# A change to a kernel

A Trainium2 kernel in raw Bass for eight cores. Each change is traced through the code before it is run; then its result is given, and at the end why.

## The inputs

From the reference program:

~~~python
D_MODEL = 1024
BATCH = 8
SEQ = 2048
DEPTH = 1
DEC_BATCH = 128
DEC_SEQ = 4
PAST_LEN = 16384
PAGE_SIZE = 128
N_META = 16
POOL_WINDOWS = (2, 4, 8, 16)
N_POOL_GROUPS = len(POOL_WINDOWS)
POOL_W = D_MODEL // 2
POOL_GC = POOL_W // N_POOL_GROUPS
POOL_BUF = max(POOL_WINDOWS) - 1
CONV_W = D_MODEL - POOL_W
CONV_HEADS = 4
CONV_K = 3
CONV_BUF = CONV_K - 1
MIX_W = POOL_W + CONV_W
IN_W = POOL_W + 3 * CONV_W
D_FF = 4 * D_MODEL
EPS = 1e-6
kernel_name = "hymba_pool_shortconv_decode_step"
def setup_inputs(seed: int = 0) -> dict:
    key = jax.random.key(seed)
    ks = jax.random.split(key, 16)
    f32 = jnp.float32
    n = lambda k, s, sc: jax.random.normal(k, s, f32) * sc
    return {
        "x_prompt": n(ks[0], (BATCH, SEQ, D_MODEL), 1.0),
        "x_sample": n(ks[1], (DEC_BATCH, DEC_SEQ, D_MODEL), 1.0),
        "state_pool": n(ks[2], (DEPTH, DEC_BATCH, POOL_BUF, POOL_W), 1.0),
        "state_conv": n(ks[3], (DEPTH, DEC_BATCH, CONV_BUF, CONV_W), 1.0),
        "meta_tokens": n(ks[4], (N_META, D_MODEL), 1.0),
        "norm1_g": 1.0 + n(ks[5], (DEPTH, D_MODEL), 0.05),
        "w_in": n(ks[6], (DEPTH, D_MODEL, IN_W), D_MODEL ** -0.5),
        "pool_w": n(ks[7], (DEPTH, N_POOL_GROUPS, POOL_GC, POOL_GC), POOL_GC ** -0.5),
        "pool_scale": 1.0 + n(ks[8], (DEPTH, POOL_W), 0.1),
        "conv_w": n(ks[9], (DEPTH, CONV_K, CONV_W), CONV_K ** -0.5),
        "w_out": n(ks[10], (DEPTH, MIX_W, D_MODEL), MIX_W ** -0.5),
        "norm2_g": 1.0 + n(ks[11], (DEPTH, D_MODEL), 0.05),
        "w1": n(ks[12], (DEPTH, D_MODEL, D_FF), D_MODEL ** -0.5),
        "w2": n(ks[13], (DEPTH, D_FF, D_MODEL), D_FF ** -0.5),
        "final_g": 1.0 + n(ks[14], (D_MODEL,), 0.05),
    }
~~~

## The kernel

This version passes the check below. Parts that the changes do not touch are left out, as marked.

~~~python
import contextlib
import numpy as np
import concourse.bass as bass
import concourse.mybir as mybir
from concourse.bass_utils import run_bass_kernel_spmd
F32 = mybir.dt.float32
BF16 = mybir.dt.bfloat16
U8 = mybir.dt.uint8
ALU = mybir.AluOpType
AF = mybir.ActivationFunctionType
N_CORES = 8
D = 1024
# ... lines 13 to 18 left out
POOL_WIN = (2, 4, 8, 16)
PROMPT_COLS = (448, 464, 464, 448, 224)
NG = len(PROMPT_COLS)
LAST = NG - 1
SKIP = tuple(NMETA if g == 0 else 0 for g in range(NG))
CSKIP = tuple(NMETA - 2 if g == 0 else 0 for g in range(NG))
# ... lines 25 to 27 left out
NB = max(N_IN)
H = 16
UL = H + max(PROMPT_COLS)
NBLK = 4
NSTEP = NBLK * NG
# ... lines 33 to 37 left out
class Engine:
    def __init__(self, queue):
        self.queue = queue
        self.passed = {}
    def wait_ge(self, sem, count):
        if count > self.passed.get(id(sem), 0):
            self.queue.wait_ge(sem, count)
            self.passed[id(sem)] = count
def build_nc():
    nc = bass.Bass("TRN2", target_bir_lowering=False)
    def din(name, shape):
        return nc.dram_tensor(name, list(shape), F32, kind="ExternalInput").ap()
    def dout(name, shape):
        return nc.dram_tensor(name, list(shape), F32, kind="ExternalOutput").ap()
# ... lines 52 to 95 left out
    ONES = carve(128 * 2, BF16)
# ... lines 97 to 138 left out
    A2 = [carve(8 * NB * 2, BF16, "p (c n) -> p c n", c=8, at=o) for o in A2_OFF]
    MD1_OFF = MD_OFF + 8 * NB * 2
    WS1 = [{j: wtile(R2 + (3 * u + q) * 2048) for q, j in enumerate((1, 2, 4))} for u in range(2)]
    SPLIT = [carve(2 * 256 * 2, BF16, "p (k f) -> p k f", k=2, at=o) for o in (R2 + 16384, MD1_OFF + 6144)]
    WS2 = [{1: wtile(R2 + 12288), 2: wtile(R2 + 14336), 4: wtile(MD1_OFF)}, {1: wtile(MD1_OFF + 2048), 2: wtile(MD1_OFF + 4096)}]
    assert R2 + 16384 + 1024 <= A2_OFF[0] and MD1_OFF + 6144 + 1024 <= CV_OFF
    HALF = 4 * (NB // 2) * 2
    ASUM_OFF, XSUM_OFF, RT_OFF = CV_OFF, CV_OFF + 3 * HALF, CV_OFF + 6 * HALF
    RT = [carve(NB * 4, F32, at=RT_OFF + j * NB * 4) for j in range(4)]
    assert RT_OFF + 4 * NB * 4 <= cur[0]
    RB = [carve(2 * NB * 4, F32, "p (t n) -> p t n", t=2, at=MD1_OFF + i * 2 * NB * 4) for i in range(2)]
    S3L = [[wtile(R0 + (2 * layer + u) * 2048) for u in range(2)] for layer in range(2)]
    RBL = [carve(2 * NB * 4, F32, "p (t n) -> p t n", t=2, at=R0 + 8192 + i * 2 * NB * 4) for i in range(2)]
    SQL = [carve(2 * NB * 4, F32, "p (t n) -> p t n", t=2, at=H2_OFF[0] + i * 2 * NB * 4) for i in range(2)]
    ACCL = carve(2 * NB * 4, F32, "p (t n) -> p t n", t=2, at=H2_OFF[1])
    HIL, LOL = (carve(NB * 2, BF16, at=H2_OFF[1] + 2 * NB * 4 + i * NB * 2) for i in range(2))
    RSL = carve(NB * 4, F32, at=H2_OFF[1] + 2 * NB * 4 + 2 * NB * 2)
    assert 4 * NB * 4 <= 8 * N_IN[0] * 2 and 4 * NB * 4 <= 8 * N_IN[1] * 2
    HIN, LON = (carve(NB * 2, BF16, at=R0 + 8192 + i * NB * 2) for i in range(2))
    RSN = carve(NB * 4, F32, at=R0 + 8192 + 2 * NB * 2)
    def squares(v):
        n = M_OUT[v % 5]
        at = [H2_OFF[0], H2_OFF[0] + 2 * NB * 4, H2_OFF[1], H2_OFF[1] + 2 * NB * 4]
        if v == 11:
            at = [H2_OFF[2], at[2], H2_OFF[2] + 2 * NB * 4, at[3]]
        return [carve(2 * n * 4, F32, "p (t n) -> p t n", t=2, at=o) for o in at]
    TSQ = carve(2 * M_OUT[LAST] * 4, F32, "p (t n) -> p t n", t=2, at=RT_OFF)
    OUT = [carve(8 * TM * 4, F32, "p (k n) -> p k n", k=8, at=H2_OFF[2 + i]) for i in range(2)]
    WIN0K = WIN[0].rearrange("p c k e -> p (c k e)").rearrange("p (k c e) -> p k c e", k=8, c=4)
    SQ4 = (SQ[0], SQ[1], ACC, CV0)
    psall = nc.alloc_psum_tensor("psall", [128, 4096], F32).ap()
    PSP = [psall[:, i * 1024:(i + 1) * 1024].rearrange("p (t n) -> p t n", t=2) for i in range(4)]
    def ubuf(g):
        return U1 if g == 1 else UB
    def cvbuf(g, p):
        return CVL[:, 2 * p:2 * p + 2, :] if g == LAST else (CV0, CV1)[p]
    def xcols(g, k0, k1):
        return X[g][:, k0:k1, SKIP[g]:]
    def xhalves(g):
        h = M_OUT[g] // 2
        return [[H2[g][:, 4 * k:4 * k + 4, SKIP[g] + c * h:SKIP[g] + (c + 1) * h] for c in range(2)] for k in range(2)]
    def ahalves(i):
        h = M_OUT[i % NG] // 2
        return [[A2[i % 2][:, 4 * k:4 * k + 4, c * h:(c + 1) * h] for c in range(2)] for k in range(2)]
    def sums_at(off, g):
        h = M_OUT[g] // 2
        return [carve(4 * h * 2, BF16, "p (k n) -> p k n", k=4, at=off + j * 4 * h * 2) for j in range(4 if g == LAST else 3)]
    def xsums(i):
        t = sums_at(XSUM_OFF, i % NG)
        return {1: t[0], 2: t[1], 4: t[2], 3: t[3] if i % NG == LAST else xhalves(i % NG)[0][1]}
    def asums(i):
        t = sums_at(ASUM_OFF, i % NG)
        return {1: t[0], 2: t[1], 4: t[2], 3: ahalves(i)[0][1]}
    def w1q(b, u):
        return [[W1H[b % 2][h][:, 4 * k:4 * k + 4, 256 * u:256 * u + 256] for k in range(2)] for h in range(2)]
    def w2q(u):
        return [[W2B[:, 2 * h + u, 4 * k:4 * k + 4, :] for k in range(2)] for h in range(2)]
    def w1s(b, u, j):
        return [WS1[u][j] if j != 3 else w1q(b, u)[1][0] if b < NBLK - 1 else S3L[0][u]]
    def w2s(b, u, j):
        if j == 3:
            return [w2q(u)[1][0] if b < NBLK - 1 else S3L[1][u]]
        return SPLIT if (u, j) == (1, 4) else [WS2[u][j]]
    def rows(pieces, k):
        return pieces[0][:, k, :] if len(pieces) == 1 else pieces[k // 2][:, k % 2, :]
    def stats(v):
        if v in (10, 11):
            return squares(v)[1:], squares(v)[0], HIN, LON, RSN
        return (SQ, ACC, HI, LO, RS) if v < 10 else (SQL, ACCL, HIL, LOL, RSL)
    def square_at(v, j):
        sq, acc, hi, lo, rs = stats(v)
        return acc if j == 0 else sq[j - 1] if v in (10, 11) else sq[j % 2]
    def four(kind, i):
        return [(kind, i, p) for p in range(4)]
    def two(kind, g):
        return [(kind, g, p) for p in range(2)]
    ROUND = (two("u", 0) + two("u", 1) + two("c", 0) + two("h", 0) + [("c", 1, 0), ("b", 0, 0), ("c", 1, 1), ("b", 0, 1)] + two("h", 1) + four("o", 0)
             + two("b", 1) + four("o", 1) + two("u", 2) + two("c", 2) + two("h", 2) + two("b", 2) + two("u", 3) + two("c", 3) + two("h", 3) + two("b", 3)
             + four("o", 2) + two("u", 4) + two("c", 4) + two("h", 4) + four("o", 3) + two("b", 4) + four("f", 0) + four("o", 4) + four("f", 1))
    DORDER = {i: (0, 1, 2, 3) if i == 18 else (0, 2, 1, 3) for i in DOWN8}
    for i in range(NSTEP - 3):
        ROUND += [("D", i, u) for u in range(2)] if i in DOWN7 else [("d", i, p) for p in DORDER[i]]
        ROUND += [("U", i + 2, u) for u in range(2)]
# ... lines 222 to 228 stand in the diff
            lo, hi = (3 * p + 2, 3 * p) if uses // 2 % 2 == 0 else (3 * p, 3 * p + 2)
            uses += 1
# ... lines 231 to 237 stand in the diff
                BEFORE[unit + (first,)] = [held[q]] if q in held else []
                held[q] = unit + (first,)
            continue
        if kind == "d":
            q = DPLACE[g][DORDER[g].index(p)]
        elif kind == "f" and g in FPLACE:
            q = FPLACE[g][p]
        else:
            q, turn = turn % 3, turn + 1
        PLACE[unit] = q
        BEFORE[unit] = list(dict.fromkeys(held[j] for j in (2 * q, 2 * q + 1) if j in held))
        held[2 * q] = held[2 * q + 1] = unit
        reach[2 * q] = reach[2 * q + 1] = (TM if (kind, g) in (("f", NSTEP - 1), ("f", NSTEP)) else M_OUT[g % NG] if kind in "odf"
                                           else N_IN[g] - {"u": 0, "c": CSKIP[g], "h": CSKIP[g], "b": SKIP[g]}[kind])
    def pair(kind, g, p):
        return PLACE[kind, g, p]
    def bank(kind, i, u, first):
        return psall[:, 512 * BANKS[kind, i, u][first]:512 * BANKS[kind, i, u][first] + M_OUT[i % NG]]
    def ups(i):
        return 2 * sum(j < i for j in UP7)
    def downs(i):
        return 2 * sum(j < i for j in DOWN7)
    def plain(i):
        return 4 * sum(j < i for j in DOWN8)
    def relus(i):
        return 4 * (i - ups(i) // 2)
    def firsts(i):
        return 4 * (i - ups(i) // 2)
    def norm_src(v, k0, k1):
        return X[v][:, k0:k1, :] if v < 5 else xcols(v % 5, k0, k1)
    def norm_n(v):
        return N_IN[v] if v < 5 else M_OUT[v % 5]
    def norm_dst(v, k):
        g = v % 5
        return H2[g][:, k:k + 1, :] if v < 5 else H2[g][:, k:k + 1, SKIP[g]:] if v < 10 else xcols(g, k, k + 1)
    def norm_gain(v):
        return (g1T, g2T, fgT)[v // 5]
    def chain(v):
        return 5 * (v - 2)
    def taps(g):
        return 4 * min(g, 2) + 3 * max(g - 2, 0)
    def tail_pair(p):
        return PSP[(p + 1) % 2]
    def tail_squares(half, p):
        return (TSQ if p == 0 else SQL[p % 2])[:, :, half * TM:half * TM + TM]
    SQUARE_V = (0, 5, 76, 80)
    with contextlib.ExitStack() as st:
        def sem(name):
            return st.enter_context(nc.semaphore(name))
        cst_in, pwf_in, sp_in, sc_in = sem("cst_in"), sem("pwf_in"), sem("sp_in"), sem("sc_in")
        x_in = [[sem("x%d_%d_in" % (g, j)) for j in range(4)] if g < 2 else sem("x%d_in" % g) for g in range(NG)]
        win0_in = [sem("win0_%d_in" % j) for j in range(4)]
        win_in = [None] + [[sem("win%d_%d_in" % (q, c)) for c in range(4)] for q in range(1, 4)]
        wout_in = [sem("wout%d_in" % j) for j in range(2)]
        w1_in = [[sem("w1_%d_%d_in" % (i, h)) for h in range(2)] for i in range(2)]
        w2_in = [sem("w2_%d_in" % p) for p in range(4)]
        npp_out, nps_out, ncp_out, ncs_out, y_out = sem("npp_out"), sem("nps_out"), sem("ncp_out"), sem("ncs_out"), sem("y_out")
        ones_set, ones32_set, zero_set, psc_set = sem("ones_set"), sem("ones32_set"), sem("zero_set"), sem("psc_set")
        gained_v, gained_a, first_sq, first_sum = sem("gained_v"), sem("gained_a"), sem("first_sq"), sem("first_sum")
        cast_v, cast_a = sem("cast_v"), sem("cast_a")
        u_full, c_full, h_full, b_full, o_full = sem("u_full"), sem("c_full"), sem("h_full"), sem("b_full"), sem("o_full")
        f_full, d_full, t_full, stat_full, fold_full = sem("f_full"), sem("d_full"), sem("t_full"), sem("stat_full"), sem("fold_full")
        u_out_v, u_out_a, us_out, c_out_v, c_out_a, cs_out = sem("u_out_v"), sem("u_out_a"), sem("us_out"), sem("c_out_v"), sem("c_out_a"), sem("cs_out")
        u_taken = sem("u_taken")
        z_done, y_done, x_mixed, relu_done, x_added = sem("z_done"), sem("y_done"), sem("x_mixed"), sem("relu_done"), sem("x_added")
        squared_v, squared_a = sem("squared_v"), sem("squared_a")
        up_full, up_last_full, down_full, down_last_full = sem("up_full"), sem("up_last_full"), sem("down_full"), sem("down_last_full")
        down_added, down_last_added, taken, made = sem("down_added"), sem("down_last_added"), sem("taken"), sem("made")
        seeded = sem("seeded")
        rectified, raised = sem("rectified"), sem("raised")
        w1_sum, w1_diff, w2_sum, w2_diff = sem("w1_sum"), sem("w1_diff"), sem("w2_sum"), sem("w2_diff")
        x_sum, x_diff, a_sum = sem("x_sum"), sem("x_diff"), sem("a_sum")
        u_halo, scan0_done, scan_done, ws_kept, pool0_done, pool_done, spool = (sem("u_halo"), sem("scan0_done"), sem("scan_done"), sem("ws_kept"),
                                                                                 sem("pool0_done"), sem("pool_done"), sem("spool"))
        tap = [sem("tap%d" % c) for c in range(4)]
        stap = [sem("stap%d" % c) for c in range(4)]
        z_halo = [sem("z_halo%d" % c) for c in range(4)]
        pws_set, wout_folded = sem("pws_set"), sem("wout_folded")
        sq_done, sum_chain, hi_done, ln_done, rs_done, applied = sem("sq_done"), sem("sum_chain"), sem("hi_done"), sem("ln_done"), sem("rs_done"), sem("applied")
        t_added, t_sq, t_sum, t_gain_a, t_gain_p, t_ln, t_rs, t_scaled = (sem("t_added"), sem("t_sq"), sem("t_sum"), sem("t_gain_a"), sem("t_gain_p"),
# ... lines 318 to 340 left out
        def emptied(kind, g, p, first=0):
            if kind == "U":
                n = ups(g) + p + 1
                return built(n, 12) if first == 5 else lifted(n, 21 if first == 1 else 11)
            if kind == "D":
                return added(downs(g) + p + 1, {1: 4, 5: 3, 2: 2}[first])
            if kind == "u":
                return (u_out_v, p + 1) if g == 0 else (u_taken, p + 1) if g == 1 else (u_out_a, 2 * (g - 2) + p + 1) if g < LAST else (us_out, p + 1)
            if kind == "c":
                return (c_out_v, 2 * g + p + 1) if g < 2 else (c_out_a, 2 * (g - 2) + p + 1) if g < LAST else (cs_out, p + 1)
            if kind == "h":
                return z_done, 2 * g + p + 1
            if kind == "b":
                return y_done, 2 * g + p + 1
            if kind == "f":
                return relu_done, relus(g) + p + 1
            if kind == "d":
                return x_added, plain(g) + DORDER[g].index(p) + 1
            return x_mixed, 4 * g + p + 1
# ... lines 360 to 422 left out
        def _(queue):
            e = Engine(queue)
            def claim(kind, g, p):
                for before in BEFORE[kind, g, p]:
                    e.wait_ge(*emptied(*before))
                if kind == "d" and g == 5 and PLACE[kind, g, p] == 3:
                    e.wait_ge(applied, 64)
                return PSP[PLACE[kind, g, p]]
            def warm(n):
                for _ in range(n):
                    queue.matmul(out=PSP[2][:, 1, 0:128], lhsT=ONES, rhs=ONES, start=True, stop=True)
# ... lines 434 to 459 left out
            def stat(v):
                n = norm_n(v)
                sq, acc, hi, lo, rs = stats(v)
# ... lines 463 to 465 left out
                else:
                    e.wait_ge(applied, 8 * (v - 4) + 8)
                if v >= 10:
                    e.wait_ge(x_added, plain(16))
                queue.matmul(out=PSP[3][:, v % 2, 0:n], lhsT=ONES, rhs=hi[:, 0:n], start=True, stop=False)
                queue.matmul(out=PSP[3][:, v % 2, 0:n], lhsT=ONES, rhs=lo[:, 0:n], start=False, stop=True).then_inc(stat_full, 1)
            def fold(q):
                e.wait_ge(pws_set, q + 1)
                e.wait_ge(wout_in[0], 16)
                if q == 0:
                    e.wait_ge(rs_done, 4)
                else:
                    e.wait_ge(wout_folded, q)
                for t in range(2):
                    ins = queue.matmul(out=PSP[3][:, t, :], lhsT=PWS[:, q, :], rhs=WOUT[:, q, t * 512:(t + 1) * 512], start=True, stop=True)
                ins.then_inc(fold_full, 1)
            def in_proj(kind, g, p, full, fold_at=None, stat_at=None, sum_at=None):
                q = "uchb".index(kind)
                skip = {"u": 0, "c": CSKIP[g], "h": CSKIP[g], "b": SKIP[g]}[kind]
                n = N_IN[g] - skip
                ps = claim(kind, g, p)
                for t in range(2):
                    c = 2 * p + t
                    if q:
                        e.wait_ge(win_in[q][c], 16)
                    for k in range(8):
                        if stat_at is not None and stat_at[0:2] == (t, k):
                            stat(stat_at[2])
                        if sum_at == (t, k):
                            second_stat()
                        if g >= 2:
                            e.wait_ge(applied, 8 * (g - 2) + k + 1)
                        ins = queue.matmul(out=ps[:, t, 0:n], lhsT=WIN0K[:, k, c, :] if q == 0 else WIN[q][:, c, k, :], rhs=H2[g][:, k, skip:],
                                           start=(k == 0), stop=(k == 7))
                    if t == 0 and fold_at is not None:
                        fold(fold_at)
                ins.then_inc(full, 1)
            def mixed_chunk(g, k):
                if k == 0:
                    e.wait_ge(pool0_done, g + 1)
                    if g == LAST:
                        e.wait_ge(spool, 1)
                elif k < 4:
                    e.wait_ge(pool_done, 3 * g + k)
                    if g == LAST:
                        e.wait_ge(spool, (5, 10, 16)[k - 1])
                else:
                    e.wait_ge(y_done, 2 * g + (k - 4) // 2 + 1)
                if g == 0:
                    if k < 4:
                        e.wait_ge(wout_folded, k + 1)
                    else:
                        e.wait_ge(wout_in[1], 16)
            def out_proj(g, p, stat_at=None):
                n, m = M_OUT[g], MD[g % 2]
                order = (4, 5, 6, 7, 0, 1, 2, 3) if g == 0 else (4, 5, 0, 1, 2, 3, 6, 7)
                ps = claim("o", g, p)
                parts = (order[:6], order[6:]) if p == 0 else (order,)
                for part in parts:
                    for t in range(2):
                        d = 2 * p + t
                        for k in part:
                            if stat_at is not None and stat_at[0:2] == (t, k):
                                stat(stat_at[2])
                            mixed_chunk(g, k)
                            ins = queue.matmul(out=ps[:, t, 0:n], lhsT=WOUT[:, k, d * 128:(d + 1) * 128], rhs=m[:, k, 0:n],
                                               start=(k == order[0]), stop=(k == order[7]))
                ins.then_inc(o_full, 1)
            def up(i, p, stat_at=None):
                b, g = divmod(i, NG)
                n, h = M_OUT[g], p // 2
                ps = claim("f", i, p)
                e.wait_ge(w1_in[b % 2][h], 16 * (b // 2 + 1))
                for t in range(2):
                    f = 2 * (p % 2) + t
                    for k in range(8):
                        if stat_at is not None and stat_at[0:2] == (t, k):
                            stat(stat_at[2])
                        if b == 0:
                            e.wait_ge(applied, 8 * (3 + g) + k + 1)
# ... lines 546 to 551 stand in the diff
                    for k in range(4):
# ... lines 553 to 563 stand in the diff
                for h in range(2):
# ... lines 565 to 572 stand in the diff
                e.wait_ge(*w1_ready(b, u, 1))
                e.wait_ge(*x_ready(i, 1))
                product("U", i, u, 5, 5, w1s(b, u, 1), xs[1], up_full)
            def up_body(i, u, between=None):
                b, x, n = i // NG, xhalves(i % NG), ups(i) + u
                w, xs = w1q(b, u), xsums(i)
                e.wait_ge(*w1_ready(b, u, 2))
                e.wait_ge(*x_ready(i, 2))
                e.wait_ge(*took(n + 1, 1))
                product("U", i, u, 6, 1, w1s(b, u, 2), xs[2], up_full)
                product("U", i, u, 2, 2, [w[0][1]], x[1][0], up_full)
                if between is not None:
                    between()
                e.wait_ge(*w1_ready(b, u, 4))
                e.wait_ge(*took(n + 1, 5))
                product("U", i, u, 3, 5, w1s(b, u, 4), x[1][1], up_full)
                e.wait_ge(*w1_ready(b, u, 3))
                e.wait_ge(*x_ready(i, 3))
                e.wait_ge(*took(n + 1, 6))
                product("U", i, u, 7, 1, w1s(b, u, 3), xs[3], up_full)
            def up_last(i, u):
                b, n = i // NG, ups(i) + u
                e.wait_ge(*x_ready(i, 4))
                e.wait_ge(*built(n + 1, 22))
                product("U", i, u, 4, 1, [w1q(b, u)[1][1]], xsums(i)[4], up_last_full)
            def down_head(i, u):
                b, x = i // NG, ahalves(i)
                w, xs = w2q(u), asums(i)
                e.wait_ge(w2_in[u], 16 * (b + 1))
                e.wait_ge(w2_in[2 + u], 16 * (b + 1))
                for p in range(4):
# ... lines 604 to 611 stand in the diff
                e.wait_ge(*w2_ready(b, u, 1))
                e.wait_ge(*a_ready(i, 1))
                product("D", i, u, 5, 5, w2s(b, u, 1), xs[1], down_full)
            def down_body(i, u):
                b, x, n = i // NG, ahalves(i), downs(i) + u
                w, xs = w2q(u), asums(i)
                e.wait_ge(*w2_ready(b, u, 2))
                e.wait_ge(*a_ready(i, 2))
                e.wait_ge(seeded, n + 1)
                product("D", i, u, 6, 1, w2s(b, u, 2), xs[2], down_full)
                product("D", i, u, 2, 2, [w[0][1]], x[1][0], down_full)
                e.wait_ge(*w2_ready(b, u, 4))
                e.wait_ge(*added(n + 1, 5))
                product("D", i, u, 3, 5, w2s(b, u, 4), x[1][1], down_full)
                e.wait_ge(*w2_ready(b, u, 3))
                e.wait_ge(*a_ready(i, 3))
                e.wait_ge(*added(n + 1, 6))
                product("D", i, u, 7, 1, w2s(b, u, 3), xs[3], down_full)
            def down_last(i, u):
                n = downs(i) + u
                e.wait_ge(*a_ready(i, 4))
                e.wait_ge(*added(n + 1, 7))
                product("D", i, u, 4, 1, [w2q(u)[1][1]], asums(i)[4], down_last_full)
            def down(i, p, last=None):
                b, g = divmod(i, NG)
                n = M_OUT[g]
                ps = claim("d", i, p)
                e.wait_ge(w2_in[p], 16 * (b + 1))
                for t in range(2):
                    for f in range(8):
                        hidden(e, i, f // 2)
                        ins = queue.matmul(out=ps[:, t, 0:n], lhsT=W2B[:, p, f, t * 128:(t + 1) * 128], rhs=A2[i % 2][:, f, 0:n],
                                           start=(f == 0), stop=(f == 7))
# ... lines 645 to 650 stand in the diff
                for t in range(2):
                    f = 2 * (p % 2) + t
                    for k in range(8):
                        ins = queue.matmul(out=ps[:, t, 0:TM], lhsT=W1H[1][h][:, k, f * 128:(f + 1) * 128], rhs=H2[LAST][:, k, lo:lo + TM],
                                           start=(k == 0), stop=(k == 7))
                ins.then_inc(f_full, 1)
            def tail_down(half, p, part=None):
                i = 4 * half + p
                if i < 2:
                    e.wait_ge(relu_done, relus(NSTEP) + (2, 4)[i])
                else:
                    e.wait_ge(t_added, i - 1)
                for t in range(2):
                    for f in range(8):
                        hidden(e, NSTEP - 1 + half, f // 2)
                        if part is not None and (t, f) == part:
                            tail_stat(0)
                        ins = queue.matmul(out=tail_pair(p)[:, t, 0:TM], lhsT=W2B[:, p, f, t * 128:(t + 1) * 128], rhs=A2[1][:, f, half * TM:half * TM + TM],
                                           start=(f == 0), stop=(f == 7))
                ins.then_inc(t_full, 1)
            def tail_stat(half):
                out = PSP[2][:, half, 0:TM]
                e.wait_ge(t_sum, (3, 4)[half])
                parts = (0, 2, 3) if half else (0,)
                for p in parts:
                    if p:
                        e.wait_ge(t_sq, 4 * half + p + 1)
                    for t in range(2):
                        ins = queue.matmul(out=out, lhsT=ONES32, rhs=tail_squares(half, p)[:, t, :], start=(p + t == 0), stop=(p == parts[-1] and t == 1))
                ins.then_inc(stat_full, 1)
            e.wait_ge(ones_set, 1)
            warm(90)
            e.wait_ge(ones32_set, 1)
            for j in range(4):
                first_stat(j)
                if j < 3:
                    warm(8)
            for j in range(4):
                u_step(0, j)
            for j in range(4):
                u_step(1, j)
            in_proj("c", 0, 0, c_full)
            in_proj("c", 0, 1, c_full, sum_at=(0, 4))
            for p in range(2):
                in_proj("h", 0, p, h_full)
            in_proj("c", 1, 0, c_full)
            in_proj("b", 0, 0, b_full)
            in_proj("c", 1, 1, c_full)
            in_proj("b", 0, 1, b_full)
            in_proj("h", 1, 0, h_full, fold_at=0)
            fold(1)
            in_proj("h", 1, 1, h_full, fold_at=2)
            fold(3)
            for p in range(4):
                out_proj(0, p)
            for p in range(2):
                in_proj("b", 1, p, b_full)
            out_proj(1, 0, stat_at=(0, 1, 2))
            out_proj(1, 1)
            out_proj(1, 2)
            out_proj(1, 3, stat_at=(1, 4, 3))
            in_proj("u", 2, 0, u_full)
            in_proj("u", 2, 1, u_full, stat_at=(1, 4, 4))
            for kind, full in (("c", c_full), ("h", h_full), ("b", b_full)):
                for p in range(2):
                    in_proj(kind, 2, p, full)
            for p in range(2):
                in_proj("u", 3, p, u_full)
            for p in range(2):
                in_proj("c", 3, p, c_full)
            in_proj("h", 3, 0, h_full)
            in_proj("h", 3, 1, h_full, stat_at=(0, 3, 5))
            for p in range(2):
                in_proj("b", 3, p, b_full)
            for p in range(4):
                out_proj(2, p)
            for p in range(2):
                in_proj("u", 4, p, u_full)
            in_proj("c", 4, 0, c_full, stat_at=(0, 5, 6))
            in_proj("c", 4, 1, c_full)
# ... lines 731 to 795 left out
        def add_squares(e, queue, v, j):
            n = norm_n(v)
            sq, acc, hi, lo, rs = stats(v)
# ... lines 799 to 805 left out
        def fold_sum(e, queue, v):
            n = norm_n(v)
            sq, acc, hi, lo, rs = stats(v)
            e.wait_ge(sum_chain, chain(v) + 3)
            queue.tensor_tensor(out=acc[:, 0, 0:n], in0=acc[:, 0, 0:n], in1=acc[:, 1, 0:n], op=ALU.add).then_inc(sum_chain, 1)
        def low_part(e, queue, v):
            n = norm_n(v)
            sq, acc, hi, lo, rs = stats(v)
            e.wait_ge(hi_done, v - 1)
            e.wait_ge(stat_full, v)
            queue.tensor_tensor(out=lo[:, 0:n], in0=acc[:, 0, 0:n], in1=hi[:, 0:n], op=ALU.subtract).then_inc(sum_chain, 1)
# ... lines 817 to 833 left out
        def spool_add(e, queue, c, level):
            L, Hh, step = 304, 240, 16 << level
            lo = Hh - (POOL_WIN[c] - 2) * 16 + 16 * sum(2 << i for i in range(level))
# ... lines 837 to 842 left out
            queue.tensor_tensor(out=PT[level % 2][:, lo:L], in0=src[:, lo:L], in1=src[:, lo - step:L - step], op=ALU.add).then_inc(spool, 1)
# ... lines 844 to 848 left out
        def free_a2(e, i, p):
# ... lines 850 to 859 left out
            else:
                before = min(i, NSTEP - 1) - 2
                if before in DOWN7:
                    e.wait_ge(down_last_full, downs(before + 1))
                else:
                    e.wait_ge(d_full, plain(before + 1))
# ... lines 866 to 868 left out
        def _(queue):
# ... lines 870 to 893 left out
            def scaled_out(g, p, dst, lo, hi, off, power, done):
                kind = "u" if done is u_out_v else "c"
                r = RSD[g][power - 1][:, lo:hi]
                e.wait_ge(rs_done, 2 * g + power)
                queue.tensor_tensor(out=dst, in0=PSP[pair(kind, g, p)][:, :, lo - off:hi - off], in1=r.unsqueeze(1).to_broadcast([128, 2, hi - lo]),
# ... lines 899 to 916 left out
            def z_out(g, p):
                c0, lo, n = 2 * p, (0 if g == 0 else H) + CSKIP[g], PROMPT_COLS[g] + SKIP[g] - CSKIP[g]
                ps = PSP[pair("h", g, p)]
                z = ZB[:, c0:c0 + 2, lo:lo + n]
# ... lines 921 to 1102 left out
            def make(i, u, q):
# ... lines 1104 to 1108 left out
                queue.tensor_tensor(out=t, in0=bank("U", i, u, first), in1=t, op=ALU.add).then_inc(made, 1)
            def add_down(i, u, j):
# ... lines 1111 to 1116 left out
                queue.tensor_tensor(out=x, in0=bank("D", i, u, first).rearrange("p (t n) -> p t n", t=2), in1=x, op=ALU.add).then_inc(down_last_added if j == 4 else down_added, 1)
            def square(i, p, m, lo, n):
# ... lines 1119 to 1121 left out
                queue.tensor_tensor(out=A2[m][:, 2 * p:2 * p + 2, lo:lo + n], in0=r, in1=r, op=ALU.mult).then_inc(squared_v, 1)
# ... lines 1123 to 1134 left out
            queue.memset(ONES, 1.0 / D).then_inc(ones_set, 1)
            queue.memset(ONES32, 1.0 / D).then_inc(ones32_set, 1)
# ... lines 1137 to 1532 left out
        def _(queue):
# ... lines 1534 to 1584 left out
            def high(v):
# ... lines 1586 to 1588 left out
                sq, acc, hi, lo, rs = stats(v)
                queue.copy(out=hi[:, 0:n], in_=acc[:, 0, 0:n]).then_inc(hi_done, 1)
# ... lines 1591 to 1666 left out
            def square(i, p, m, lo, n):
                e.wait_ge(relu_done, relus(i) + p + 1)
                free_a2(e, i, p)
                queue.activation(out=A2[m][:, 2 * p:2 * p + 2, lo:lo + n], in_=rbuf(i, p)[:, :, 0:n], func=AF.Square).then_inc(squared_a, 1)
# ... lines 1671 to 1676 left out
            def take(i, u, j):
                n, m = ups(i) + u, M_OUT[i % NG]
                e.wait_ge(*upped(n + 1, j))
                if j == 1:
                    for before in BEFORE["U", i, u, 2]:
                        e.wait_ge(*emptied(*before))
                    out = bank("U", i, u, 2)
# ... lines 1684 to 1690 left out
                queue.copy(out=out, in_=bank("U", i, u, 5 if j == 5 else 1)).then_inc(taken, 1)
            def seed(i, u):
                e.wait_ge(*downed(downs(i) + u + 1, 1))
                for before in BEFORE["D", i, u, 2]:
                    e.wait_ge(*emptied(*before))
                queue.copy(out=bank("D", i, u, 2), in_=bank("D", i, u, 1)).then_inc(seeded, 1)
            def lifted_from(i, u, q):
                return bank("U", i, u, 1 if q == 21 else 2) if q in (21, 11) else kept(u, {12: 6, 22: 5}[q])[:, 0:M_OUT[i % NG]]
# ... lines 1699 to 1707 left out
            def raise_(i, u, q):
# ... lines 1709 to 1713 left out
                out = A2[i % 2][:, 4 * f + 2 * u:4 * f + 2 * u + 2, c * h:(c + 1) * h]
# ... lines 1715 to 2074 left out
def kernel(x_prompt, x_sample, state_pool, state_conv, meta_tokens, norm1_g, w_in, pool_w, pool_scale, conv_w,
# ... lines 2076 to 2093 left out
    for c in range(N_CORES):
        m = dict(shared)
        sl = slice(c * NSEQ_S, (c + 1) * NSEQ_S)
        xs = x_sample[sl].transpose(1, 0, 2).reshape(NS, D)
# ... lines 2098 to 2111 left out
    y_prompt = np.empty((N_CORES, SEQ, D), np.float32)
    y_sample = np.empty((N_CORES * NSEQ_S, TS, D), np.float32)
# ... lines 2114 to 2117 left out
    for c in range(N_CORES):
# ... lines 2119 to 2122 left out
        y_sample[sl] = y[SEQ:].reshape(TS, NSEQ_S, D).transpose(1, 0, 2)
# ... lines 2124 to 2128 left out
~~~

## The check

Each version is built for the chip and then run in the instruction-level simulator with its race detector on. The run must end, and the outputs must be finite and agree with the reference within bounds. A version can fail by a data race, a semaphore race, a deadlock, NaN or inf, wrong values, a read of memory that it has not written, or a refusal by the build. The simulator fills memory that was never written with NaN and refuses most reads of bytes that still belong to an earlier tile. The race detector takes semaphore waits and drains, with what follows from them, as order. Queue order serves between TensorE's matmuls and transposes, except in the row-tile case below; on another engine it does not order a compute instruction's write after an earlier compute instruction's read, whatever the distance. It also counts as data races, when nothing orders them, two engines on one PSUM bank and 32-partition quadrant, reads included; two matmuls from different row tiles of one tiling mode into one bank and quadrant; and two Pool instructions in which different Q7 cores both read or both write the same 16 partitions, the cores being counted from each operand's start partition. A wait on an engine's compute instruction covers its earlier compute instructions. Most reads of SBUF or PSUM bytes last written under another tensor's name are refused, padding included.

## Change 1, to the kernel above

~~~diff
--- before.py
+++ after.py
@@ -222,7 +222,7 @@
     ROUND += [("D", 17, u) for u in range(2)] + four("d", 18) + four("f", NSTEP - 1) + four("f", NSTEP)
     DPLACE = {0: (0, 1, 0, 2), 5: (3, 0, 1, 2), 10: (3, 0, 1, 2), 15: (3, 0, 1, 2), 18: (0, 1, 0, 1)}
     FPLACE = {NSTEP - 1: (2, 0, 1, 2), NSTEP: (0, 1, 2, 0)}
-    PLACE, BANKS, BEFORE, FILL, held, reach, turn, uses = {}, {}, {}, {}, {}, {}, 0, 0
+    PLACE, BANKS, BEFORE, WIDEN, held, reach, turn, uses = {}, {}, {}, {}, {}, {}, 0, 0
     for kind, g, p in ROUND:
         unit = (kind, g, p)
         if kind in "UD":
@@ -231,7 +231,7 @@
             BANKS[unit] = {1: lo, 5: 3 * p + 1, 2: hi}
             m = M_OUT[g % NG]
             if reach[hi] < m:
-                FILL[unit] = reach[hi], m
+                WIDEN[held[hi]] = WIDEN.get(held[hi], ()) + ((hi, reach[hi], m),)
             reach[lo] = reach[3 * p + 1] = m
             reach[hi] = max(reach[hi], m)
             for first, q in BANKS[unit].items():
@@ -546,6 +546,10 @@
                         ins = queue.matmul(out=ps[:, t, 0:n], lhsT=W1H[b % 2][h][:, k, f * 128:(f + 1) * 128], rhs=H2[g][:, k, SKIP[g]:],
                                            start=(k == 0), stop=(k == 7))
                 ins.then_inc(f_full, 1)
+            def widen(unit, x):
+                for q, lo, hi in WIDEN.get(unit, ()):
+                    half = (hi - lo) // 2
+                    queue.matmul(out=psall[:, 512 * q + lo:512 * q + hi], lhsT=ONES, rhs=x[:, 0:2, 0:half], start=False, stop=True, skip_group_check=True)
             def product(kind, i, u, j, first, w, x, done):
                 h, out = M_OUT[i % NG] // 2, bank(kind, i, u, first)
                 for t in range(2):
@@ -553,11 +557,8 @@
                         ins = queue.matmul(out=out[:, t * h:(t + 1) * h], lhsT=rows(w, k)[:, t * 128:(t + 1) * 128], rhs=x[:, k, 0:h],
                                            start=(j == first != 2 and t + k == 0), stop=(t == 1 and k == 3), skip_group_check=True)
                 ins.then_inc(done, 1)
-            def fill(kind, i, u, x):
-                for before in BEFORE[kind, i, u, 2]:
-                    e.wait_ge(*emptied(*before))
-                lo, hi = FILL[kind, i, u]
-                queue.matmul(out=bank(kind, i, u, 2)[:, lo:hi], lhsT=ONES, rhs=x[:, 0, 0:hi - lo], start=False, stop=True, skip_group_check=True)
+                if j == 4:
+                    widen((kind, i, u, 1), x)
             def up_head(i, u):
                 b, x, n = i // NG, xhalves(i % NG), ups(i) + u
                 w, xs = w1q(b, u), xsums(i)
@@ -565,8 +566,6 @@
                     e.wait_ge(w1_in[b % 2][h], 16 * (b // 2 + 1))
                 for before in BEFORE["U", i, u, 1]:
                     e.wait_ge(*emptied(*before))
-                if ("U", i, u) in FILL:
-                    fill("U", i, u, x[0][0])
                 product("U", i, u, 1, 1, [w[0][0]], x[0][0], up_full)
                 for before in BEFORE["U", i, u, 5]:
                     e.wait_ge(*emptied(*before))
@@ -604,8 +603,6 @@
                     hidden(e, i, p)
                 for before in BEFORE["D", i, u, 1]:
                     e.wait_ge(*emptied(*before))
-                if ("D", i, u) in FILL:
-                    fill("D", i, u, x[0][0])
                 product("D", i, u, 1, 1, [w[0][0]], x[0][0], down_full)
                 for before in BEFORE["D", i, u, 5]:
                     e.wait_ge(*emptied(*before))
@@ -645,6 +642,7 @@
                     if t == 0 and last is not None:
                         last()
                 ins.then_inc(d_full, 1)
+                widen(("d", i, p), A2[i % 2])
             def tail_up(half, p):
                 lo, h = half * TM, p // 2
                 ps = claim("f", NSTEP - 1 + half, p)
~~~

### Trace

1. The hunks, in order.
- Hunk 1: table `FILL` becomes `WIDEN`.
- Hunk 2: an entry was keyed by the unit that needs wider columns. It is now keyed by `held[hi]`, the bank's previous holder, and stores `(hi, reach[hi], m)`.
- Hunk 3: new TensorE helper `widen(unit, x)`, a matmul with `start=False` into columns `lo:hi` of bank `q`. It has no wait and no increment.
- Hunk 4: `fill`, with its waits on `emptied` of the bank's holder, goes. `product` calls `widen((kind, i, u, 1), x)` after `j == 4`.
- Hunks 5 and 6: the `fill` calls leave `up_head` and `down_head`.
- Hunk 7: `down` calls `widen(("d", i, p), A2[i % 2])` after its `then_inc(d_full, 1)`.

2. What the matmul is for. In `take` and `seed`, ScalarE copies into the `first=2` bank, and product 2 then accumulates there, because `j == first != 2` is false and so `start` is False. The Trainium skill (PSUM) states that engine writes do not set `has_written`, and that a matmul without `first_mm` overwrites where the bit is clear. Columns that the last group with `start=True` did not reach must therefore be written once by TensorE before product 2. `reach` counts those columns. The purpose survives only if every key recorded is one for which `widen` is called.

3. Which keys arise? The units before the loop number 2+2+2+2+4+2+4+2+4+8+8+4+6+4+2+4+4+4 = 68, all placed by `turn % 3`. The last, `f 1`, takes pairs 1, 2, 0, 1. Then `d 0` runs with `DORDER[0]` = (0, 2, 1, 3) and `DPLACE[0]` = (0, 1, 0, 2): p=0 in pair 0, p=2 in pair 1, p=1 in pair 0, p=3 in pair 2. The final holders are d(0,1) in banks 0 and 1, d(0,2) in banks 2 and 3, d(0,3) in banks 4 and 5. `reach` is `M_OUT[0]` for all six banks. The definition of `M_OUT` is left out; `PROMPT_COLS` and `SKIP` point to 448, 464, 464, 448 for the first four groups, since `z_out` counts `PROMPT_COLS[g] + SKIP[g] - CSKIP[g]` columns.

4. First trip, U(2,0): `uses` is 0, so `lo, hi = (2, 0)` with middle bank 1 and m=464. `reach[0]` is 448, below 464, so `WIDEN[("d", 0, 1)] = ((0, 448, 464),)`. U(2,1): `uses` is 1, `lo, hi = (5, 3)`, `held[3]` is d(0,2), so `WIDEN[("d", 0, 2)] = ((3, 448, 464),)`. Both keys have kind "d", and `down` calls `widen` for them.

5. Middle trip. After U 2 all six banks reach 464. D 1 (m=464, `uses` 2 and 3) adds none. U(3,0) has m=448 and `uses` 4: lo=2, hi=0, so `reach[2]` and `reach[1]` fall to 448. D(2,0) has `uses` 6: lo=0, hi=2, m=464. `reach[2]` is 448, so the key is `held[2]`, that is ("U", 3, 0, 1), the role-1 bank. This fits the call in `product`, and product 4 is the last one written to role 1. For bank lo of one pair of uses becoming hi of the next, the key always ends in 1, as far as this alternation runs; after a `d` unit the key is a "d" unit. The key side closes.

6. Operand legality. For d(0,1): `half = 8`, output `psall[:, 448:464]`, 16 columns; the right operand is `A2[0][:, 0:2, 0:8]`, 16 columns; `ONES` is [128, 128] bf16. Both operands are bf16 in SBUF, and A2 has just been read by the same matmul loop. For U(3,0): `xsums(3)[4]` is `t[2]` with four rows of 224 columns; the slice `[:, 0:2, 0:8]` is inside and was read by product 4. Bank offset 464 of 512 is inside one bank. Nothing unwritten is read.

7. Does the written junk spoil a result? In d(0,1) the reader takes columns 0:448, and the new matmul writes 448:464. In U(3,0), `bank` is 448 wide. The seed copy later replaces all 464 columns, and the bits stay set since no `start=True` intervenes in that bank. Values close.

8. Order against the reader of the old holder: this is what the removed `fill` guarded with `e.wait_ge(*emptied(*before))`. In `down`:
 `ins.then_inc(d_full, 1)`
 `widen(("d", i, p), A2[i % 2])`
The increment sits on the last product matmul, before the new one. For d(0,1), index 2 in `DORDER[0]`, `d_full` becomes 3; the new matmul then writes bank 0. The emptying is counted by `x_added`, which `emptied("d", ...)` returns as the release of the pair. That read takes PSP[0], banks 0 and 1, all 128 partitions. Does anything hold the new matmul until `x_added`, or hold the reader until the new matmul ends? The helper has neither wait nor increment. A wait on `d_full` >= 3 covers the matmul that carries it and earlier ones, not the later one. The read's own wait line is left out, so for the d case the ordering rests on that count.

9. Could disjoint columns excuse it? The Trainium skill (PSUM) says that two engines on one bank and quadrant collide even at disjoint columns of the bank, and that it is safe only with different quadrants or banks. The new matmul has 128 output partitions, so all four quadrants of bank 0 are written. Column distance does not help.

10. The same question for product 4, where more lines are printed. `up_last` issues product 4 into role 1 with `done = up_last_full`, and `ins.then_inc(done, 1)` precedes `if j == 4: widen(...)`. `lifted_from` returns `bank("U", i, u, 1)` for q = 21, so that bank is read for the activations after the fourth product; `emptied("U", ..., 1)` is `lifted(n, 21)`. For U(3,1) the read of bank 5 may start once `up_last_full` is raised, while the new matmul writes bank 5, columns 448:464. For U(3,1) no edge joins them. In the D case, `add_down` reads `bank("D", ...)` on VectorE with j=4 after the last product, with the same shape of fault wherever a D unit is the key.

11. Could later waits repair it? The next unit's head waits on `emptied` of its own banks before its products, but the new matmul stands ahead of that wait on the TensorE queue, so the wait cannot delay it. The later ScalarE copy into the role-2 bank waits on `upped` or `downed`, which covers the new matmul; that pair is ordered. Only the read of the old contents is exposed. No new wait exists, so no deadlock follows, and no increment changed.

12. Forecast. The new matmul falls after the increment that frees the reader, in the bank the reader is taking: banks 0 and 3 for d(0,1) and d(0,2), then bank 5 for U(3,1). With the `emptied` waits gone, nothing orders TensorE's write against the VectorE or ScalarE read. Values and keys hold, so the first failure expected is a PSUM bank race. The remaining doubt is the left-out read waits, which would have to name a later TensorE increment.

Verdict before the run: it fails with a data race (chance of passing: 4 in 100).

### Result

The version failed with a data race.

~~~text
PsumBankConflict: PSUM bank conflict (core 0): DVE READ(psall) and the earlier PE WRITE(psall) both use PSUM bank 3, partitions 0-31, and nothing orders them: the earlier instruction is PE instruction #1264 and engine DVE is only synchronized with PE instructions through #1263.
Prior Instruction I-1581 :  PE Matmult out=[dt.float32@psall_set+1984:[[4096, 128], [1, 16]]] in=[dt.bfloat16@big_set+85312:[[106368, 128], [464, 2], [1, 8]], dt.bfloat16@big_set+51200:[[106368, 128], [1, 128]]] start_tensor_calc=False stop_tensor_calc=True tile_size=(128, 128) tile_position=(0, 0) 
Current Instruction I-6760 : DVE TensorTensor out=[dt.float32@big_set+1872:[[53184, 128], [464, 2], [1, 448]]] in=[dt.float32@psall_set+1024:[[4096, 128], [512, 2], [1, 448]], dt.float32@big_set+1872:[[53184, 128], [464, 2], [1, 448]]] op=AluOpType.add  update:S[x_added]++1
~~~

## Trying a fix

Step 8 found it, first seen at bank 3: `d_full` sits on PE #1263, `widen` for ("d", 0, 2) is #1264 at offset 1984 = 3·512 + 448, and the `x_added` read spans 1024 onward. Product 4 has the same slip; both increments must cover `widen`.

~~~diff
--- before.py
+++ after.py
@@ -547,8 +547,9 @@
                                            start=(k == 0), stop=(k == 7))
                 ins.then_inc(f_full, 1)
-            def widen(unit, x):
+            def widen(unit, x, ins):
                 for q, lo, hi in WIDEN.get(unit, ()):
                     half = (hi - lo) // 2
-                    queue.matmul(out=psall[:, 512 * q + lo:512 * q + hi], lhsT=ONES, rhs=x[:, 0:2, 0:half], start=False, stop=True, skip_group_check=True)
+                    ins = queue.matmul(out=psall[:, 512 * q + lo:512 * q + hi], lhsT=ONES, rhs=x[:, 0:2, 0:half], start=False, stop=True, skip_group_check=True)
+                return ins
             def product(kind, i, u, j, first, w, x, done):
                 h, out = M_OUT[i % NG] // 2, bank(kind, i, u, first)
@@ -557,7 +558,7 @@
                         ins = queue.matmul(out=out[:, t * h:(t + 1) * h], lhsT=rows(w, k)[:, t * 128:(t + 1) * 128], rhs=x[:, k, 0:h],
                                            start=(j == first != 2 and t + k == 0), stop=(t == 1 and k == 3), skip_group_check=True)
+                if j == 4:
+                    ins = widen((kind, i, u, 1), x, ins)
                 ins.then_inc(done, 1)
-                if j == 4:
-                    widen((kind, i, u, 1), x)
             def up_head(i, u):
                 b, x, n = i // NG, xhalves(i % NG), ups(i) + u
@@ -642,6 +643,6 @@
                     if t == 0 and last is not None:
                         last()
+                ins = widen(("d", i, p), A2[i % 2], ins)
                 ins.then_inc(d_full, 1)
-                widen(("d", i, p), A2[i % 2])
             def tail_up(half, p):
                 lo, h = half * TM, p // 2
~~~

The unit's increment now rides on its last matmul, widening included, so readers of the old bank and the later rewriting of A2 or the sums wait for it. Counts are unchanged. The widening still follows every `start=True` of its bank, so its bits survive, and it stands behind the holder's own waits. The remaining risk is a wrong width or key at the `LAST` group that the early race hid; the printed alternation makes that unlikely. Chance of passing: 90 in 100.

The patched version passed the check.

The run confirms that carrying `d_full` and `done` on the matmul returned by `widen` closes the race; the patched version was not run on a chip. This cures the fault and keeps the change whole: no `emptied` wait returns. It gives up the reader's start before the widening ends, an overlap that one bank does not allow. The `d_full` wait in `free_a2` now covers the helper's reads of `A2` as well. That the later rewriting of the sums waits on an increment which now covers the helper rests on lines that are left out. The two hunks that move increments were run together, so neither is proven alone.

## Why change 1 failed

The deciding rule comes from the check and the message: a wait on an engine's compute instruction covers its earlier compute instructions, not a later one on its queue. Before the change the removed `fill` first ran `e.wait_ge(*emptied(*before))`, so the reader had finished. The Trainium skill (PSUM) gives error 1004 and wrong reads for such a collision, so a chip is exposed too (not run).

The trace in hindsight. Step 8 decided it, with step 9 closing the excuse of disjoint columns. The bank and columns of step 4 are those of the message, and the 448 that step 3 inferred for group 0 is borne out by the width of the read. Steps 8 and 12 left the reader's own waits open, since those lines are left out; the message settles them for the d case. Step 10's second place, product 4 with `up_last_full`, is not in the message, so the failing run does not settle it; the patched version does not have it, as the increment there now follows the widening too. Step 11 says that only the read of the old contents is exposed, which goes further than the printed lines: the helper also reads `A2` or the sums after the increment, and the waits before the sums are rewritten are left out.

To carry over. When a PSUM write is moved from the new user of a bank to the old one and its waits go, check that the increment which releases the old reader covers that write, or that the write still waits for the reader, because disjoint columns of one bank and quadrant give no protection.
